# A change to a kernel

A Trainium2 kernel in Tile. Each change is traced through the code before it is run; then its result is given, and at the end why.

## The inputs

From the reference program:

~~~python
D_MODEL = 1024
BATCH = 1
SEQ = 256
DEPTH = 2
HEAD_DIM = 64
A_HEADS = 4
IDX_HEADS = 8
IDX_DIM = 64
DSA_TOPK_MAX = 256
DSA_IDX_SCALE = (IDX_HEADS ** -0.5) * (IDX_DIM ** -0.5)
B_HEADS = 4
MOBA_BLOCK = 256
MOBA_TOPK = 3
MOBA_Q_CHUNK = 64
C_HEADS = 8
Q_BLOCK = 128
D_FF = 2816
ROPE_THETA = 10000.0
RMS_EPS = 1e-6
A_WIDTH = A_HEADS * HEAD_DIM
B_WIDTH = B_HEADS * HEAD_DIM
C_WIDTH = C_HEADS * HEAD_DIM
MIX_WIDTH = A_WIDTH + B_WIDTH + C_WIDTH
IN_SIZES = (A_WIDTH, HEAD_DIM, HEAD_DIM, IDX_HEADS * IDX_DIM, IDX_DIM, IDX_HEADS,
            B_WIDTH, B_WIDTH, B_WIDTH,
            C_WIDTH, C_WIDTH, C_WIDTH, C_HEADS, C_WIDTH)
IN_WIDTH = sum(IN_SIZES)
kernel_name = "hybrid_dsa_moba_fox_macaron"
_drawn_inputs = setup_inputs
def setup_inputs(seed: int = 0) -> dict:
    key = jax.random.key(seed)
    ks = jax.random.split(key, 24)
    def w(k, shape, fan_in):
        return jax.random.normal(k, shape, jnp.float32) * (fan_in ** -0.5)
    def gain(k, shape):
        return 1.0 + 0.05 * jax.random.normal(k, shape, jnp.float32)
    return {
        "x": jax.random.normal(ks[0], (BATCH, SEQ, D_MODEL), jnp.float32),
        "ffn1_norm": gain(ks[1], (DEPTH, D_MODEL)),
        "ffn1_w_gate": w(ks[2], (DEPTH, D_MODEL, D_FF), D_MODEL),
        "ffn1_w_up": w(ks[3], (DEPTH, D_MODEL, D_FF), D_MODEL),
        "ffn1_w_down": w(ks[4], (DEPTH, D_FF, D_MODEL), D_FF),
        "mix_norm": gain(ks[5], (DEPTH, D_MODEL)),
        "w_in": w(ks[6], (DEPTH, D_MODEL, IN_WIDTH), D_MODEL),
        "forget_bias": jax.random.uniform(ks[7], (DEPTH, C_HEADS), jnp.float32, 1.0, 4.0),
        "a_q_norm": gain(ks[8], (DEPTH, HEAD_DIM)),
        "a_k_norm": gain(ks[9], (DEPTH, HEAD_DIM)),
        "b_q_norm": gain(ks[10], (DEPTH, HEAD_DIM)),
        "b_k_norm": gain(ks[11], (DEPTH, HEAD_DIM)),
        "c_q_norm": gain(ks[12], (DEPTH, HEAD_DIM)),
        "c_k_norm": gain(ks[13], (DEPTH, HEAD_DIM)),
        "w_out": w(ks[14], (DEPTH, MIX_WIDTH, D_MODEL), MIX_WIDTH),
        "ffn2_norm": gain(ks[15], (DEPTH, D_MODEL)),
        "ffn2_w_gate": w(ks[16], (DEPTH, D_MODEL, D_FF), D_MODEL),
        "ffn2_w_up": w(ks[17], (DEPTH, D_MODEL, D_FF), D_MODEL),
        "ffn2_w_down": w(ks[18], (DEPTH, D_FF, D_MODEL), D_FF),
    }
def setup_inputs(seed=0):
    import zlib
    import numpy as np
    out = dict(_drawn_inputs(seed))
    spreads = {}
    factors = {'a_q_norm': 6.051,
     'a_k_norm': 5.381,
     'b_q_norm': 6.539,
     'b_k_norm': 7.018,
     'c_q_norm': 6.051,
     'c_k_norm': 5.632}
    for name, (base, spread) in spreads.items():
        noise = np.random.default_rng([zlib.crc32(name.encode()), seed]).standard_normal(out[name].shape)
        drawn = base * np.exp(spread * noise) if base else spread * noise
        out[name] = __import__('jax').numpy.asarray(drawn.astype(out[name].dtype))
    for name, factor in factors.items():
        out[name] = (out[name] * factor).astype(out[name].dtype)
    return out
~~~

## The kernel

This version passes the check below. Parts that the changes do not touch are left out, as marked.

~~~python
import itertools
from contextlib import ExitStack
import numpy as np
import concourse.bass as bass
import concourse.tile as tile
from concourse import mybir
from concourse._compat import with_exitstack
F32 = mybir.dt.float32
F32R = mybir.dt.float32r
I32 = mybir.dt.int32
AF = mybir.ActivationFunctionType
ALU = mybir.AluOpType
AX = mybir.AxisListType
PSUM = bass.MemoryType.PSUM
P = 128
S = 256
D = 1024
KT = D // P
DFF = 2816
NF = DFF // P
DEPTH = 2
HD = 64
TOPK = 64
EPS = 1e-6
NEG = -1e30
IDX_SCALE = (8 ** -0.5) * (64 ** -0.5)
RSQRT_MAGIC = 1597463007.0 - (1 << 22) - (1 << 30)
RAW_BUFS = 5
SPLIT_BUFS = 8
HID_BUFS = 6
DOWN_LAG = 4
OUT_TAIL = 3
HALVES_AHEAD = 2
WARM = 6
BRIDGE = 3
# ... lines 36 to 42 stand in the diff
    m10 d8 m11 d9 v7 e10 o3 f8 f9 e11 h h
    d10 d11 v9 o4 f10 f11
"""
B_TURN, A_ROPE, B_STEP, A_ROOT, A_TURN, SUMS_STEP = 18, 18, 20, 22, 27, 25.2
CHUNKS = [
    ("iq", [(384, 512, 0)]),
    ("ib", [(896, 328, 0), (3272, 8, 328)]),
    ("b", [(1224, 512, 0)]),
    ("a", [(0, 384, 0)]),
    ("ck", [(2248, 512, 0)]),
    ("cq", [(1736, 512, 0)]),
    ("cv", [(2760, 512, 0)]),
    ("cg", [(3280, 512, 0)]),
]
OUT_ORDER = [2, 3, 0, 1, 4, 5, 6, 7]
class Weights:
    def __init__(self, tc, raw_pool, split_pool):
        self.nc = tc.nc
        self.raw_pool, self.split_pool = raw_pool, split_pool
        self.raws, self.units = [], []
        self.raw_tiles, self.split_tiles, self.srcs = {}, {}, {}
# ... lines 64 to 66 left out
    def add_raw(self, shape, parts):
        self.raws.append((shape, parts))
        self.left.append(0)
        return len(self.raws) - 1
    def add_unit(self, raw, view, n, shape):
        self.units.append((raw, view, n, shape))
        self.left[raw] += 1
    def issue(self):
        while self.n_dma < len(self.raws) and self.n_dma < self.n_raw_done + RAW_BUFS:
            shape, parts = self.raws[self.n_dma]
            n = shape[0] * shape[1]
            t = self.raw_pool.tile([P, 2048], F32, name="raw", tag="raw")
            self.raw_tiles[self.n_dma] = t[:, :n].rearrange("p (a b) -> p a b", a=shape[0])
            if self.n_dma >= self.by_hand:
                for i in range(len(parts)):
                    self.load(self.n_dma, i)
            self.n_dma += 1
    def load(self, raw, i):
        at, src = self.raws[raw][1][i]
        self.nc.sync.dma_start(self.raw_tiles[raw][at], src)
    def pump(self, count=1, low=None):
        for _ in range(count):
# ... lines 89 to 94 left out
    def high_tiles(self):
        raw, view, n, shape = self.units[self.n_split]
        src = view(self.raw_tiles[raw])
        h = self.split_pool.tile([P, 1024], F32R, name="wh", tag="wh")
        l = self.split_pool.tile([P, 1024], F32R, name="wl", tag="wl")
        hv = h[:, :n].rearrange("p (a b) -> p a b", a=shape)
        lv = l[:, :n].rearrange("p (a b) -> p a b", a=shape)
        self.split_tiles[self.n_split] = (hv, lv)
        self.srcs[self.n_split] = src
        self.n_split += 1
        return src, hv, lv
    def high(self):
        src, hv, _ = self.high_tiles()
        self.nc.scalar.copy(hv, src)
    def low(self, engine=None):
        hv, lv = self.split_tiles[self.n_low]
        (engine or self.nc.vector).tensor_tensor(lv, self.srcs[self.n_low], hv.bitcast(F32), op=ALU.subtract)
        self.low_done()
    def low_done(self):
        del self.srcs[self.n_low]
# ... lines 115 to 120 left out
    def take(self):
        while self.n_low <= self.n_used:
            self.low()
        r = self.split_tiles.pop(self.n_used)
        self.n_used += 1
        return r
@with_exitstack
def kernel_body(ctx: ExitStack, tc: tile.TileContext, x, ffn1_norm, ffn1_w_gate, ffn1_w_up, ffn1_w_down,
                      mix_norm, w_in, forget_bias, a_q_norm, a_k_norm, b_q_norm, b_k_norm, c_q_norm, c_k_norm,
                      w_out, ffn2_norm, ffn2_w_gate, ffn2_w_up, ffn2_w_down, const, out):
    nc = tc.nc
    cp = ctx.enter_context(tc.tile_pool(name="cp", bufs=1))
    raw_pool = ctx.enter_context(tc.tile_pool(name="raw", bufs=RAW_BUFS))
    split_pool = ctx.enter_context(tc.tile_pool(name="split", bufs=SPLIT_BUFS))
    xp = ctx.enter_context(tc.tile_pool(name="xp", bufs=1))
    hp = ctx.enter_context(tc.tile_pool(name="hp", bufs=HID_BUFS))
    tp = ctx.enter_context(tc.tile_pool(name="tp", bufs=9))
# ... lines 138 to 148 stand in the diff
    cst = cp.tile([P, 644], F32, name="cst")
    ident = cp.tile([P, P], F32, name="ident")
    rows, more_rows = tmp(P)[:16], tmp(P)[:32]
    gT = cp.tile([P, 48], F32, name="gT")
    def load_gains(to, g, eng):
        eng.dma_start(to, g.rearrange("l (k p) -> (l k) p", p=P))
    def turn_gains():
        ps = bank("gu")
        T.transpose(ps[:, :16], rows, ident[:16, :16])
        V.tensor_copy(gT[:, 0:16], ps[:, :16])
    ones = cp.tile([P, P], F32, name="ones")
    G.memset(ones, 1.0)
    minus_half = cp.tile([P, 32], F32, name="minus_half")
    G.memset(minus_half, -0.5)
    G.affine_select(out=ident, in_=ones, pattern=[[-1, P]], compare_op=ALU.is_equal, fill=0.0, base=0,
                    channel_multiplier=1)
    def load_x(mp):
        cols = slice(256 * mp, 256 * mp + 256)
        nc.sync.dma_start(trunk[:, :, cols], x[0].rearrange("(t p) d -> p t d", p=P)[:, :, cols])
    load_x(0)
    load_gains(rows, ffn1_norm, nc.scalar)
    A.activation(tmp(P), ones, AF.Exp)
    def head_gains(l):
        gb = at.tile([P, 6, HD], F32, name="gb", tag="sg")
        for i, g in enumerate((a_q_norm, a_k_norm, b_q_norm, b_k_norm, c_q_norm, c_k_norm)):
            nc.sync.dma_start(gb[:, i], bass.AP(tensor=g.tensor, offset=g.offset + l * HD, ap=[[0, P], [1, HD]]))
        return gb
    W = Weights(tc, raw_pool, split_pool)
    def add_ffn(wg, wu, wd, first=False):
        gsrc, usrc, dsrc = (w.rearrange("(k p) c -> p k c", p=P) for w in (wg, wu, wd))
        rid = {}
        def half(kind, i):
            j = i // 2
            if (kind, j) not in rid:
                if kind == "d":
                    rid[kind, j] = W.add_raw((2, D), [(np.s_[:], dsrc[:, 2 * j:2 * j + 2, :])])
                else:
                    src = gsrc if kind == "g" else usrc
                    src = src[:, :, 256 * j:256 * j + 256]
# ... lines 188 to 211 left out
        for _, cols in CHUNKS:
# ... lines 213 to 235 left out
    for mp in range(2, 4):
        load_x(mp)
    for i in range(2):
        W.load(i, 2)
    load_gains(more_rows[0:16], mix_norm, nc.sync)
    load_gains(more_rows[16:32], ffn2_norm, nc.sync)
# ... lines 242 to 255 left out
    cqa = [at.tile([P, 8, HD], F32, name=f"cqa{t}", tag=f"cqa{t}") for t in range(2)]
    cka = [at.tile([P, 8, HD], F32, name=f"cka{t}", tag=f"cka{t}") for t in range(2)]
    va = [at.tile([P, 8, HD], F32, name=f"va{t}", tag=f"va{t}") for t in range(2)]
    head_of = cp.tile([P, 4, P], F32R, name="head_of")
    lf = at.tile([P, 2, 4, 32], F32, name="lf", tag="lf")
    vA = [at.tile([P, HD], F32, name=f"vA{t}", tag=f"vA{t}") for t in range(2)]
    vB = [at.tile([P, 4, HD], F32, name=f"vB{t}", tag=f"vB{t}") for t in range(2)]
    G.memset(lf, 0.0)
    def mm(o, l, r, start, stop):
        T.matmul(o, l, r, start=start, stop=stop, skip_group_check=True)
    def mm3(o, lhs, rhs, start, stop):
        mm(o, lhs[0], rhs[0], start, False)
        mm(o, lhs[0], rhs[1], False, False)
        mm(o, lhs[1], rhs[0], False, stop)
    def rsqrt(dst, src, per, n, tag):
        y = sm.tile([P, 32], F32, name="y_" + tag, tag="y_" + tag, bufs=1)[:, :n]
        V.tensor_scalar(dst, src, per, EPS, op0=ALU.mult, op1=ALU.add)
        G.tensor_tensor(y, dst, minus_half[:, :n], op=ALU.pow)
        return y
    class Norm:
        def __init__(self, which, l):
            self.col = 16 * which + 8 * l
# ... lines 278 to 301 stand in the diff
            A.activation(tmp(512), trunk[:, t, 512 * c:512 * c + 512], AF.Square,
                         accum_out=self.ss[:, 2 * c + t:2 * c + t + 1])
        def sums(self):
            a = sm.tile([P, 2], F32, name="msq", tag="msq")
# ... lines 306 to 320 stand in the diff
            start, stop)
    def residual(q, ps, factor, cols=slice(0, 512)):
        t, c = q % 2, q // 2
        d = trunk[:, t, 512 * c + cols.start:512 * c + cols.stop]
        V.scalar_tensor_tensor(d, ps, factor, d, op0=ALU.mult, op1=ALU.add)
        return d
    def ffn(norm, nxt, aside=None, first=False):
        hid = {}
        def down(k):
            w = W.take()
            for q in range(4):
                tokens(acc[q], q, hid[k], w, k == 0, False)
            del hid[k]
        def finish(ks):
            ws = [(k, W.take()) for k in ks]
            dst = out[0].rearrange("(t p) d -> p t d", p=P)
            for q in range(4):
                for c in ((0, 512),) if q < 3 else ((0, 256), (256, 512)):
                    c = slice(*c)
                    o = bank("gu")[:, :S] if c.start else acc[q][:, c]
                    if c.start:
                        residual(q, acc[q][:, c], 0.25, c)
                    for k, w in ws:
                        tokens(o, q, hid[k], w, c.start > 0 and k == ks[0], k == ks[-1], c)
                    d = residual(q, o, 0.25, c)
                    at = 512 * (q // 2) + c.start
                    nc.sync.dma_start(dst[:, q % 2, at:at + c.stop - c.start], d)
        class Pair:
            def __init__(self, ws=None):
                self.ws = ws or [[[v[:, k] for k in range(KT)] for v in W.take()] for _ in range(2)]
                self.ps = [bank("gu").rearrange("p (a b) -> p a b", a=2) for _ in range(2)]
            def wide(self, ks):
                for w, ps in zip(self.ws, self.ps):
                    for k in ks:
                        mm(ps, w[0][k], norm.x[:, k], k == 0, False)
            def narrow(self, ks):
                for w, ps in zip(self.ws, self.ps):
                    for k in ks:
                        mm(ps[:, 0], w[1][k], norm.h[:, k], False, k == KT - 1)
            def swapped(self, between):
                for w, ps in zip(self.ws, self.ps):
                    for k in range(KT):
                        mm(ps[:, 0], w[1][k], norm.h[:, k], k == 0, False)
# ... lines 364 to 368 left out
            def both(self, ks=range(KT)):
                self.wide(ks)
                self.narrow(ks)
                return self.ps
        def summed(ps):
            o = tmp(S)
            A.copy(o, ps[:, 1])
            V.tensor_tensor(o, ps[:, 0], o, op=ALU.add)
            return o
        def gated(t_):
            V.tensor_tensor(t_, t_, norm.rb, op=ALU.mult)
            th = tmp(S)
            A.activation(th, t_, AF.Tanh, scale=0.5)
            return t_, th
        def hidden(f, t_, th, u, pumps=1):
            late = f >= NF - 2
            V.tensor_tensor(t_, u, t_, op=ALU.mult)
            hh = hp.tile([P, S], F32R, name="hh", tag="hh")
            hl = hp.tile([P, S], F32R, name="hl", tag="hl")
            (V.tensor_copy if late else A.copy)(hh, t_)
            if not late:
                W.pump(pumps)
            V.tensor_tensor(hl, t_, hh.bitcast(F32), op=ALU.subtract)
            if late:
                W.pump(pumps)
            hid[f] = (hh, hl)
        def silu(t_, th):
            V.scalar_tensor_tensor(t_, th, 1.0, t_, op0=ALU.add, op1=ALU.mult)
            V.tensor_tensor(t_, t_, norm.rb, op=ALU.mult)
        def opening():
            low = [W.high_tiles() for _ in range(2)]
            p0, p1 = (Pair([[[v[:, k, f * P:(f + 1) * P] for k in range(4)] for v in (h, l)] for _, h, l in low])
                      for f in range(2))
            def split(i, m, high, E):
                src, h, l = low[i]
                ks = slice(2 * m, 2 * m + 2)
                high(h[:, ks], src[:, ks])
                E.tensor_tensor(l[:, ks], src[:, ks], h[:, ks].bitcast(F32), op=ALU.subtract)
            def wide(i, k):
                for p in (p0, p1):
                    mm(p.ps[i], p.ws[i][0][k], norm.x[:, k], k == 0, False)
# ... lines 410 to 452 stand in the diff
            src, h, _ = W.high_tiles()
            G.tensor_copy(h, src)
            W.high()
            W.low()
            W.low()
            squares(1)
            high = [W.take() for _ in range(2)]
            for f, p in enumerate((p0, p1)):
                for w, u in zip(p.ws, high):
                    for part, v in zip(w, u):
                        part.extend(v[:, k, f * P:(f + 1) * P] for k in range(4))
            return p0, p1
        lo, hi = range(KT // 2), range(KT // 2, KT)
        if first:
            p0, p1 = opening()
        else:
            p0, p1 = Pair(), Pair()
            p0.wide(lo)
            norm.half(1)
            p0.narrow(lo)
            p1.both(lo)
        W.pump()
        norm.sums()
        (g0, u0), (g1, u1) = p0.both(hi), p1.ps
        W.pump()
        g0, u0 = summed(g0), summed(u0)
        W.pump()
        p1.wide(hi)
        norm.broadcast(first)
        p1.narrow(hi)
        W.pump()
        t_, th = gated(g0)
# ... lines 485 to 488 left out
        acc = [bank("acc") for _ in range(4)]
# ... lines 490 to 531 left out
        ks = list(range(NF - DOWN_LAG, NF))
        return tail(acc, hid, ks, 0.25, nxt) if nxt else finish(ks)
    def tail(acc, rhs, ks, factor, make_norm, late=None):
# ... lines 535 to 559 left out
    def mixer_tables(l):
        gb = head_gains(l)
        for i in range(4):
# ... lines 563 to 567 left out
            G.tensor_tensor(tab[:, i, 0], cs[:, :, 0:64], gs, op=ALU.mult)
            G.tensor_tensor(tab[:, i, 1, :, 0:32], cs[:, :, 64:96], gs[:, :, 32:64], op=ALU.mult)
            G.tensor_tensor(tab[:, i, 1, :, 32:64], cs[:, :, 96:128], gs[:, :, 0:32], op=ALU.mult)
        G.tensor_tensor(gc, gb[:, 4], gb[:, 5], op=ALU.mult)
        G.tensor_scalar(gc, gc, HD ** -0.5, None, op0=ALU.mult)
    def mixer(l, norm, nxt):
        side, count = [], itertools.count()
        step = [0]
        def at_step(n, fn):
            side.append((n, next(count), fn))
# ... lines 578 to 584 left out
        def rope(x, ta, tb, E=G):
            n = x.shape[1]
            bc = lambda a: a[:, None, :].to_broadcast([P, n, a.shape[1]])
            b = tp.tile([P, S], F32, name="swapped", tag="swapped", bufs=2)
            b = heads(b[:, :n * HD], n)
            G.tensor_tensor(b[:, :, 0:32], x[:, :, 32:64], bc(tb[:, 0:32]), op=ALU.mult)
            G.tensor_tensor(b[:, :, 32:64], x[:, :, 0:32], bc(tb[:, 32:64]), op=ALU.mult)
            E.tensor_tensor(x, x, bc(ta), op=ALU.mult)
            E.tensor_tensor(x, x, b, op=ALU.add)
        def scale_heads(dst, x, rs):
            n = dst.shape[1]
            wide = x.to_broadcast([P, n, HD]) if x.shape[1] < n else x
            G.tensor_tensor(dst, wide, rs[:, :, None].to_broadcast([P, n, HD]), op=ALU.mult)
        def squares(ps, t, n):
            sq = tmp(64 * n)
            A.activation(sq, ps, AF.Square, scale=norm.r[:, t:t + 1])
            return heads(sq, n)
        def square_sums(ss, sq):
            V.tensor_reduce(ss, sq, axis=AX.X, op=ALU.add)
        def head_rs(ss, n, tag):
            return rsqrt(ss, ss, 1.0 / HD, n, tag)
        def minus(rs, n, tag):
            m = sm.tile([P, 32], F32, name="minus_" + tag, tag="minus_" + tag, bufs=1)[:, :n]
            G.tensor_scalar(m, rs, -1.0, None, op0=ALU.mult)
            return m
# ... lines 610 to 624 stand in the diff
                mm(b[:, cols], q[rows_], k[rows_], start, True)
        st = {}
        def post_iq(ps):
            rot = [[hp.tile([P, S], F32, name="iqr", tag="hl") for _ in range(2)] for t in range(2)]
            for t in range(2):
                for jj in range(2):
                    evac(rot[t][jj], ps[t][:, jj * S:(jj + 1) * S], t)
                    rope(heads(rot[t][jj], 4), cs[:, t, 0:64], cs[:, t, 64:128], V)
            def turn_iq(jj):
                if jj == 0:
                    st["iqT"] = at.tile([P, 4, S], F32, name="iqT", tag="kT")
                pairs_T(st["iqT"][:, 2 * jj:2 * jj + 2], [rot[t][jj] for t in range(2)])
            for jj in range(2):
                at_step(8 + jj, lambda jj=jj: turn_iq(jj))
        def post_ib(ps):
            ss = sm.tile([P, 2, 4], F32, name="ssbq", tag="ss")
            st["iw"] = at.tile([P, 2, 8], F32, name="iw", tag="iw")
# ... lines 642 to 644 left out
            rot = [hp.tile([P, S], F32, name="bqr", tag="hl") for _ in range(2)]
            ikd = [at.tile([P, 2, HD], F32, name=f"ikd{t}", tag=f"kd{t}") for t in range(2)]
# ... lines 647 to 649 left out
            for t in range(2):
                x = small[t][:, None, 0:64]
                rope(x, cs[:, t, 0:64], cs[:, t, 64:128], V)
                V.tensor_copy(ikd[t], x.to_broadcast([P, 2, HD]))
                V.tensor_tensor(fg[:, t], small[t][:, 72:80], fb[:, l], op=ALU.add)
                V.tensor_scalar(st["iw"][:, t], small[t][:, 64:72], IDX_SCALE, None, op0=ALU.mult)
            sq = []
            for t in range(2):
                evac(rot[t], ps[t][:, 72:328], t)
                sq.append(squares(ps[t][:, 72:328], t, 4))
                rope(heads(rot[t], 4), tab[:, 2, 0, t], tab[:, 2, 1, t])
            def bq_norm():
                for t in range(2):
                    square_sums(ss[:, t], sq[t])
                st["rb"] = minus(head_rs(ss.rearrange("p t h -> p (t h)"), 8, "bq"), 8, "b")
            at_step(9, bq_norm)
            def bq_turn():
                st["bqT"] = at.tile([P, 2, S], F32, name="bqT", tag="qs")
                pairs_T(st["bqT"], rot)
            at_step(B_TURN, bq_turn)
            def log_sigmoid():
                A.activation(la, fg, AF.Abs)
                A.activation(la, la, AF.Exp, scale=-1.0)
                A.activation(la, la, AF.Ln, bias=1.0)
                A.activation(small[0][:, 0:1], ones[:, 0:1], AF.Exp)
            at_step(SUMS_STEP - 3, log_sigmoid)
            def forget():
                for t in range(2):
                    V.scalar_tensor_tensor(lf[:, t, :, 0:8], fg[:, t, None, :].to_broadcast([P, 4, 8]), 0.0,
                                           la[:, t, None, :].to_broadcast([P, 4, 8]), op0=ALU.min, op1=ALU.subtract)
            at_step(SUMS_STEP - 2, forget)
            st["ikT"] = at.tile([P, 1, S], F32, name="ikT", tag="ikT")
            at_step(10, lambda: pairs_T(st["ikT"], [d.rearrange("p a b -> p (a b)") for d in ikd]))
            def index(t):
                n = P * (t + 1)
                per = 4 // (t + 1)
                bs = [[bank("acc") for _ in range(2)] for _ in range(t + 1)]
                for j in range(4):
                    i = j % per
                    products(bs[j // per], slice(i * n, (i + 1) * n), st["iqT"][:, j, t * P:(t + 1) * P],
                             st["ikT"][:, 0, :n], i == 0)
                sc = st["score"][t]
                for g, pair in enumerate(bs):
                    rl = [tmp(512) for _ in pair]
                    for r, b in zip(rl, pair):
                        A.activation(r, b, AF.Relu)
                    for i in range(per):
                        for e in range(2):
                            h = 2 * (g * per + i) + e
                            V.scalar_tensor_tensor(sc, rl[e][:, i * n:(i + 1) * n], st["iw"][:, t, h:h + 1],
                                                   st["cmask"][t] if h == 0 else sc, op0=ALU.mult, op1=ALU.add)
            def index_begin():
                st["score"] = [at.tile([P, P * (t + 1)], F32, name=f"score{t}", tag=f"score{t}") for t in range(2)]
                st["cmask"] = [causal[:, 0:P], causal[:, P:]]
# ... lines 704 to 706 left out
            def topk():
                m8 = [sm.tile([P, 8], F32, name="m8", tag="m8") for t in range(2)]
                for t in range(2):
                    V.max(out=m8[t], in_=st["score"][t])
                for t in range(2):
                    V.match_replace(out=st["score"][t], in_to_replace=m8[t], in_values=st["score"][t],
                                    imm_value=-3e38)
            def amask():
                am = at.tile([P, 3 * P], F32, name="amask", tag="amask")
                V.tensor_scalar(am[:, P:2 * P], st["score"][1][:, 0:P], -2e38, None, op0=ALU.is_gt)
                for t in range(2):
                    V.scalar_tensor_tensor(am[:, 2 * t * P:(2 * t + 1) * P], st["score"][t][:, t * P:(t + 1) * P],
                                           -2e38, future, op0=ALU.is_gt, op1=ALU.max)
                V.tensor_scalar(am, am, NEG, None, op0=ALU.mult)
                st["amask"] = am
# ... lines 722 to 724 left out
            def cumsum():
                b = bank("acc")[:, :S]
                mm(b, lf[:, 0].rearrange("p a b -> p (a b)"), tri, True, False)
                mm(b[:, P:], lf[:, 1].rearrange("p a b -> p (a b)"), tri[:, :P], False, True)
                fs = st["fs"] = at.tile([P, S], F32R, name="fs", tag="fs")
                A.activation(fs, b, AF.Copy, scale=-1.0)
# ... lines 731 to 735 left out
        def post_a(ps):
# ... lines 737 to 759 left out
            def a_turn():
                st["aqT"] = at.tile([P, 2, S], F32, name="aqT", tag="qs")
                st["akT"] = at.tile([P, 1, S], F32, name="akT", tag="ikT")
# ... lines 763 to 765 left out
        def post_b(ps):
# ... lines 767 to 781 left out
            def bk_turn():
                st["bkT"] = at.tile([P, 2, S], F32, name="bkT", tag="kT")
# ... lines 784 to 786 left out
            def qk_b(kind, h):
                return st["bqT"][:, h // 2], st["bkT"][:, h // 2]
            run_heads([("B", h) for h in range(4)], qk_b, "acc", lambda i, fn: at_step(B_STEP + i, fn))
        c_ss = at.tile([P, 2, 2, 8], F32, name="c_ss", tag="c_ss")
        def c_sums(i, dst, ps, when):
            sq = []
            for t in range(2):
                evac(dst[t], heads(ps[t], 8), t)
                sq.append(squares(ps[t], t, 8))
# ... lines 796 to 799 left out
        def post_ck(ps):
            c_sums(0, cka, ps, 21)
        def post_cq(ps):
            c_sums(1, cqa, ps, 25)
            for t in range(2):
                q = cqa[t]
                G.tensor_tensor(q, q, gc[:, None, :].to_broadcast([P, 8, HD]), op=ALU.mult)
            def c_norm():
                rs = head_rs(c_ss.rearrange("p i t h -> p (i t h)"), 32, "c")
                for t in range(2):
                    for i, d in enumerate((cka, cqa)):
# ... lines 811 to 815 left out
                evac(va[t], heads(ps[t], 8), t)
        def post_cg(ps):
            hr = sm.tile([P, 2], F32, name="hr", tag="hr")
            V.tensor_scalar(hr, norm.r, 0.5, None, op0=ALU.mult)
            sg = at.tile([P, 2, 512], F32, name="sg", tag="sg")
            for t in range(2):
                A.activation(sg[:, t], ps[t], AF.Tanh, scale=hr[:, t:t + 1])
            st["sg"] = sg
        def run_heads(hs, qk, tag, emit=None):
            pj, pt, op, sums, bs = {}, {}, {}, {}, {}
            blocks = ((slice(0, P), slice(0, P), slice(0, P)), (slice(P, 3 * P), slice(P, S), slice(0, S)))
            def scores(i):
                kind, h = hs[i]
                if h % 2:
                    return
                q, k = qk(kind, h)
                pair = bs[i], bs[i + 1] = bank(tag), bank(tag)
                if kind == "C":
                    for cols, _, ks in blocks:
                        products(pair, cols, head_of[:, h // 2], st["fs"][:, ks], cols.start == 0)
                for cols, qs, ks in blocks:
                    products(pair, cols, q[:, qs], k[:, ks], kind != "C" and cols.start == 0)
            def masks(i):
                kind, h = hs[i]
                b = bs.pop(i)
                mask = st["amask"] if kind == "A" else causal
                s = tmp(3 * P)
                nm = sm.tile([P, 2], F32, name="nm", tag="nm")
                for t, c in enumerate((slice(0, P), slice(P, 3 * P))):
                    scale = -1.0
                    if kind != "C":
                        col = (5 * t if kind == "A" else 4 * t) + h
                        scale = st["r" + kind.lower()][:, col:col + 1]
                    V.tensor_tensor_reduce(s[:, c], b[:, c], mask[:, c], scale, 3e38, op0=ALU.add, op1=ALU.min,
                                           accum_out=nm[:, t:t + 1])
                pj[i] = (s, nm)
            def exps(i):
                s, nm = pj[i]
                p = pp.tile([P, 3 * P], F32, name="p", tag="p", bufs=P_BUFS)
                sums[i] = sm.tile([P, 2], F32, name="sums", tag="ri", bufs=P_BUFS)
                for t, c in enumerate((slice(0, P), slice(P, 3 * P))):
                    A.activation(p[:, c], s[:, c], AF.Exp, bias=nm[:, t:t + 1], scale=-1.0,
                                 accum_out=sums[i][:, t:t + 1])
                pj[i] = p
            def divide(i):
                p, r = pj[i], sums.pop(i)
                half = (0.5, ALU.mult) if hs[i][0] == "C" else (None,)
                V.reciprocal(r, r)
# ... lines 864 to 876 stand in the diff
                    return
                b = op[i // 2] = bank(tag)[:, :S]
                ds = [pt.pop(i - 1), pt.pop(i)]
                for t in range(2):
                    qs = slice(t * P, S)
                    for j, d in enumerate(ds):
                        v = vA[t] if kind == "A" else (vB if kind == "B" else va)[t][:, h - 1 + j]
                        mm(b[HD * j:HD * (j + 1), qs], v, d[:, 2 * t * P:2 * P + t * P], t == 0, t == 1)
            def outT(i):
                kind, h = hs[2 * i]
                k = dict(A=0, B=2, C=4)[kind] + h // 2
                b = op.pop(i)
                E = V
                if kind == "C":
                    o = tmp(S)
                    V.scalar_tensor_tensor(o, st["gate"][:, h // 2], 1.0, b, op0=ALU.add, op1=ALU.mult)
                    b, E = o, G
                if k < 6:
                    hh = hp.tile([P, S], F32R, name="oh", tag="hh")
                    hl = hp.tile([P, S], F32R, name="ol", tag="hl")
                else:
                    both = tp.tile([P, 512], F32R, name="ohl", tag="tmp")
                    hh, hl = both[:, :S], both[:, S:]
                A.copy(hh, b)
                oT[k] = (hh, hl)
                E.tensor_tensor(hl, b, hh.bitcast(F32), op=ALU.subtract)
            if emit is None:
                return scores, masks, exps, divide, flip, values, outT
            for fn, whens in ((scores, (-0.5, -0.5, -0.5, -0.5)), (masks, (-0.4, 0.5, 1.5, 2.5)),
                              (exps, (0.25, 1.25, 2.8, 2.9)), (divide, (0.9, 1.4, 3.8, 3.9)),
                              (flip, (2.6, 2.7, 5.6, 5.7)), (values, (6.3, 6.3, 6.3, 6.3)), (outT, (6.8, 6.9))):
                for i, when in enumerate(whens):
                    emit(when, lambda fn=fn, i=i: fn(i))
        oT = {}
        posts = dict(iq=post_iq, ib=post_ib, a=post_a, b=post_b, ck=post_ck, cq=post_cq, cv=post_cv, cg=post_cg)
        for name, cols in CHUNKS:
            n = sum(c[1] for c in cols)
            ps = [bank("gu") for _ in range(2)]
            for u in range(4):
                w = W.take()
                for kk in range(2):
                    k = 2 * u + kk
                    for t in range(2):
                        ts = slice(t * P, (t + 1) * P)
                        mm3(ps[t][:, :n], (norm.h[:, k, ts], norm.l[:, k, ts]), [v[:, kk] for v in w],
                            k == 0, k == KT - 1)
                    if name == "iq" and k == 0:
                        norm.half(1)
                if name == "iq" and u == 1:
                    norm.sums()
                step[0] += 1
                run_side()
                W.pump(2 if name == "iq" else 1)
            posts[name](ps)
# ... lines 931 to 936 stand in the diff
            todo += [(j, hf) for j in range(HALVES_AHEAD, 8 - OUT_TAIL) for hf in range(2)]
            w = {}
            for j, hf in todo:
                if hf == 0:
                    w[j] = W.take()
                for q in (2 * hf, 2 * hf + 1):
                    tokens(acc[q], q, oT[OUT_ORDER[j]], w[j], j == 0, False)
                if hf == 1:
                    del w[j]
                    W.pump()
                yield
# ... lines 948 to 973 stand in the diff
                todo[word[0]](int(word[1:] or 0))
        do(AC_ORDER)
        for _ in halves:
            raise AssertionError
        return tail(acc, oT, OUT_ORDER[8 - OUT_TAIL:], 1.0, nxt, do)
    def before_mixer(l):
        if l == 0:
            V.memset(causal[:, P:2 * P], 0.0)
            for t in range(2):
                V.tensor_scalar(causal[:, 2 * t * P:(2 * t + 1) * P], future, NEG, None, op0=ALU.mult)
            A.copy(head_of, cst[:, 640:644, None].to_broadcast([P, 4, P]))
        mixer_tables(l)
    warm = bank("gu")
    def warm_up(n, begin=False):
        for i in range(n):
            mm(warm[:, :P], ones, ones, begin and i == 0, i == n - 1)
    warm_up(WARM, True)
    norm = Norm(0, 0)
    turn_gains()
    for l in range(DEPTH):
        norm = ffn(norm, lambda: Norm(1, l), lambda: before_mixer(l), l == 0)
        norm = mixer(l, norm, lambda: Norm(2, l))
        norm = ffn(norm, (lambda: Norm(0, l + 1)) if l + 1 < DEPTH else None)
# ... lines 997 to 999 left out
def _constants(np):
    inv = (1.0 / np.power(10000.0, np.arange(0, HD, 2, dtype=np.float64) / HD)).astype(np.float32)
    ang = np.arange(S, dtype=np.float32)[:, None] * inv[None, :]
# ... lines 1003 to 1008 left out
def kernel(**inputs):
# ... lines 1010 to 1014 left out
    for name in _INS + ["const"]:
        a = _constants(np) if name == "const" else np.ascontiguousarray(inputs[name])
        arrays[f"in_{name}_dram"] = a
        args.append(nc.dram_tensor(f"in_{name}_dram", a.shape, mybir.dt.from_np(a.dtype),
                                   kind="ExternalInput").ap())
    args.append(nc.dram_tensor("out_0_dram", (1, S, D), F32, kind="ExternalOutput").ap())
# ... lines 1021 to 1024 left out
~~~

## The check

Each version is built for the chip and then run in the instruction-level simulator with its race detector on. The run must end, and the outputs must be finite and agree with the reference within bounds. A version can fail by a data race, a semaphore race, a deadlock, NaN or inf, wrong values, a read of memory that it has not written, or a refusal by the build. The simulator fills memory that was never written with NaN and refuses most reads of bytes that still belong to an earlier tile. Tile gives a tile its slot at its first write; tiles of one tag take their slots in the order in which the code first writes them, while other ready work may be reordered; a deadlock over slots is found when the kernel is built.

## Change 1, to the kernel above

~~~diff
--- before.py
+++ after.py
@@ -36,7 +36,7 @@
 P_BUFS = 6
 AC_ORDER = """
     s0 s2 m0 e0 m1 c0 e1 m2 d0 m3 e2 d1 h h
-    s4 c1 e3 f0 f1 m4 m5 d2 g0 g1 d3 e4 h
+    s4 c1 e3 f0 f1 m4 m5 d2 g d3 e4 h
     v1 s6 e5 f2 f3 o0 m6 d4 m7 d5 h
     v3 e6 o1 f4 f5 e7 s8 h h
     m8 d6 m9 d7 v5 e8 o2 f6 f7 e9 s10 h h
@@ -138,11 +138,28 @@
     sm = ctx.enter_context(tc.tile_pool(name="sm", bufs=4))
     at = ctx.enter_context(tc.tile_pool(name="at", bufs=1))
     pp = ctx.enter_context(tc.tile_pool(name="pp", bufs=4))
-    psum = ctx.enter_context(tc.tile_pool(name="psum", bufs=4, space=PSUM))
+    psum = ctx.enter_context(tc.tile_pool(name="psum", bufs=1, space=PSUM))
     ctx.enter_context(tc.manual_schedule())
     V, A, G, T = nc.vector, nc.scalar, nc.gpsimd, nc.tensor
+    banks = {tag: psum.tile([P, 4, 512], F32, name="ps_" + tag) for tag in ("gu", "acc")}
+    in_turn = dict.fromkeys(banks, 0)
     def bank(tag):
-        return psum.tile([P, 512], F32, name="ps_" + tag, tag=tag)
+        i = in_turn[tag]
+        in_turn[tag] = (i + 1) % 4
+        return banks[tag][:, i]
+    def two(tag):
+        in_turn[tag] += in_turn[tag] % 2
+        i = in_turn[tag] % 4
+        in_turn[tag] = (i + 2) % 4
+        return banks[tag][:, i:i + 2]
+    def turn(ps, i, src):
+        for e in range(2):
+            r = slice(64 * e, 64 * e + 64)
+            T.transpose(ps[:, e, 64 * i:64 * i + 64], src[r], ident[r, r])
+    def turned(ps, i, n):
+        return ps[:, :, 64 * i:64 * (i + n)].rearrange("p e (b j) -> p b e j", j=64)
+    def by_half(ap):
+        return ap.rearrange("p (b e j) -> p b e j", e=2, j=64)
     def tmp(n):
         return tp.tile([P, 512], F32, name="tmp", tag="tmp")[:, :n]
     trunk = xp.tile([P, 2, D], F32, name="trunk")
@@ -278,24 +295,23 @@
             self.x = xp.tile([P, KT, 2, S], F32R, name="xhl", tag="xhl")
             self.h, self.l = self.x[:, :, 0], self.x[:, :, 1]
             self.ss = sm.tile([P, 4], F32, name="ss4", tag="ss4")
-        def high(self, m, src):
-            A.activation(self.h[:, m], src, AF.Copy, scale=gT[:, self.col + m:self.col + m + 1])
-        def low(self, m, src):
-            V.scalar_tensor_tensor(self.l[:, m], src, gT[:, self.col + m:self.col + m + 1],
-                                   self.h[:, m].bitcast(F32), op0=ALU.mult, op1=ALU.subtract)
-        def turn(self, mp):
-            ps = bank("acc").rearrange("p (m s) -> p m s", m=2)
-            for t in range(2):
-                for i in range(2):
-                    T.transpose(ps[:, i, t * P:(t + 1) * P], trunk[:, t, (2 * mp + i) * P:(2 * mp + i + 1) * P], ident)
+        def turn(self, ms):
+            ps = two("acc")
+            for i, m in enumerate(ms):
+                for t in range(2):
+                    turn(ps, 2 * i + t, trunk[:, t, m * P:(m + 1) * P])
             return ps
+        def parts(self, ms, ps):
+            for i, m in enumerate(ms):
+                A.activation(by_half(self.h[:, m]), turned(ps, 2 * i, 2), AF.Copy,
+                             scale=gT[:, self.col + m:self.col + m + 1])
+            for i, m in enumerate(ms):
+                V.scalar_tensor_tensor(by_half(self.l[:, m]), turned(ps, 2 * i, 2),
+                                       gT[:, self.col + m:self.col + m + 1], by_half(self.h[:, m].bitcast(F32)),
+                                       op0=ALU.mult, op1=ALU.subtract)
         def half(self, c):
-            ps = [self.turn(2 * c + i) for i in range(2)]
-            srcs = [(4 * c + i, ps[i // 2][:, i % 2]) for i in range(4)]
-            for m, src in srcs:
-                self.high(m, src)
-            for m, src in srcs:
-                self.low(m, src)
+            ms = range(4 * c, 4 * c + 4)
+            self.parts(ms, self.turn(ms))
             for t in range(2):
                 self.squares(t, c)
         def squares(self, t, c):
@@ -306,15 +322,15 @@
             V.tensor_tensor(a, self.ss[:, 0:2], self.ss[:, 2:4], op=ALU.add)
             self.r = rsqrt(a, a, 1.0 / D, 2, "n")
         def broadcast(self, more=False):
-            ps = bank("acc")
-            for t in range(2):
-                T.transpose(ps[:, t * P:(t + 1) * P], self.r[:, t:t + 1].to_broadcast([P, P]), ident)
+            ps = two("acc")
+            for t in range(2):
+                turn(ps, t, self.r[:, t:t + 1].to_broadcast([P, P]))
             if more:
-                T.transpose(ps[:, S:S + 32], more_rows, ident[:32, :32])
+                T.transpose(ps[:, 0, S:S + 32], more_rows, ident[:32, :32])
             self.rb = xp.tile([P, S], F32, name="rb", tag="rb")
-            A.copy(self.rb, ps[:, :S])
+            A.copy(by_half(self.rb), turned(ps, 0, 2))
             if more:
-                A.copy(gT[:, 16:48], ps[:, S:S + 32])
+                A.copy(gT[:, 16:48], ps[:, 0, S:S + 32])
     def tokens(o, q, hid, w, start, stop, cols=slice(0, 512)):
         t, c = q % 2, q // 2
         mm3(o, [h[:, t * P:(t + 1) * P] for h in hid], [v[:, 0, 512 * c + cols.start:512 * c + cols.stop] for v in w],
@@ -410,43 +426,31 @@
             def narrow(i, k):
                 for p in (p0, p1):
                     mm(p.ps[i][:, 0], p.ws[i][1][k], norm.h[:, k], False, False)
-            def turn(mp):
-                ps = []
-                for m in (2 * mp, 2 * mp + 1):
-                    ps.append(bank("acc")[:, :S])
-                    for t in range(2):
-                        T.transpose(ps[-1][:, t * P:(t + 1) * P], trunk[:, t, m * P:(m + 1) * P], ident)
-                return ps
-            def parts(mp, ps):
-                for i in range(2):
-                    norm.high(2 * mp + i, ps[i])
-                for i in range(2):
-                    norm.low(2 * mp + i, ps[i])
             def squares(c):
                 for t in range(2):
                     norm.squares(t, c)
-            xT = turn(0)
+            xT = norm.turn((0, 1))
             warm_up(BRIDGE)
             for m in range(2):
                 ks = (2 * m, 2 * m + 1)
-                parts(m, xT)
+                norm.parts(ks, xT)
                 split(0, m, G.tensor_copy, V)
                 split(1, m, A.copy, G)
                 for k in ks:
                     wide(0, k)
                 if m:
-                    xT = turn(2)
+                    xT = norm.turn((4, 5))
                 for k in ks:
                     narrow(0, k)
                 if m:
                     squares(0)
-                    parts(2, xT)
-                xT = turn(2 * m + 1)
+                    norm.parts((4, 5), xT)
+                xT = norm.turn((4 * m + 2, 4 * m + 3))
                 for k in ks:
                     wide(1, k)
                 for k in ks:
                     narrow(1, k)
-            parts(3, xT)
+            norm.parts((6, 7), xT)
             for _ in range(2):
                 W.low_done()
                 W.take()
@@ -610,15 +614,12 @@
         def evac(dst, ps, t, scale=None):
             A.activation(dst, ps, AF.Copy, scale=norm.r[:, t:t + 1])
         def pairs_T(dst, xs):
+            ps = two("acc")
             n = dst.shape[1]
-            for j in range(0, n, 2):
-                m = min(2, n - j)
-                ps = bank("acc")
-                for i in range(m):
-                    for t in range(2):
-                        T.transpose(ps[:, i * S + t * P:i * S + (t + 1) * P],
-                                    xs[t][:, (j + i) * P:(j + i + 1) * P], ident)
-                A.copy(dst[:, j:j + m], ps[:, :m * S].rearrange("p (h s) -> p h s", h=m))
+            for i in range(n):
+                for t in range(2):
+                    turn(ps, 2 * i + t, xs[t][:, i * P:(i + 1) * P])
+            A.copy(by_half(dst.rearrange("p h s -> p (h s)")), turned(ps, 0, 2 * n))
         def products(bs, cols, q, k, start):
             for e, b in enumerate(bs):
                 rows_ = slice(HD * e, HD * (e + 1))
@@ -864,13 +865,16 @@
                 for t, c in enumerate((slice(0, P), slice(P, 3 * P))):
                     (V if emit else G).tensor_scalar(p[:, c], p[:, c], r[:, t:t + 1], half[0], ALU.mult, *half[1:])
             def flip(i):
-                b = bank(tag)
-                for j in range(3):
-                    T.transpose(b[:, j * P:(j + 1) * P], pj[i][:, j * P:(j + 1) * P], ident)
-                d = pp.tile([P, 3 * P], F32, name="pT", tag="pT")
-                (A.copy if emit or i % 2 else V.tensor_copy)(d, b[:, :3 * P])
-                pt[i] = d
-                del pj[i]
+                if i % 2 == 0:
+                    return
+                ps = two(tag)
+                for e in range(2):
+                    p = pj.pop(i - 1 + e)
+                    for j in range(3):
+                        turn(ps, 3 * e + j, p[:, j * P:(j + 1) * P])
+                for e in range(2):
+                    d = pt[i - 1 + e] = pp.tile([P, 3 * P], F32, name="pT", tag="pT")
+                    (A.copy if emit or e else V.tensor_copy)(by_half(d), turned(ps, 3 * e, 3))
             def values(i):
                 kind, h = hs[i]
                 if h % 2 == 0:
@@ -931,6 +935,7 @@
         while side:
             step[0] += 1
             run_side()
+        in_turn["acc"] = 0
         acc = [bank("acc") for _ in range(4)]
         def out_halves():
             todo = [(j, 0) for j in range(HALVES_AHEAD)] + [(j, 1) for j in range(HALVES_AHEAD)]
@@ -948,26 +953,28 @@
         halves = out_halves()
         late_sb = xp.tile([P, 3, 4, S], F32, name="cT", tag="xhl")
         st["gate"] = late_sb[:, 2]
-        def turned(b, dst, src, E):
-            for i in range(2):
-                for t in range(2):
-                    T.transpose(b[:, i * S + t * P:i * S + (t + 1) * P], src(t, i), ident)
-            (E.copy if E is A else E.tensor_copy)(dst, b.rearrange("p (a b) -> p a b", a=2))
+        spare = banks["acc"][:, 2:4]
         def c_T(g):
-            for i, src, E in ((0, cqa, A), (1, cka, V)):
-                flat = [x.rearrange("p h d -> p (h d)") for x in src]
-                turned(acc[2 + i], late_sb[:, i, 2 * g:2 * g + 2],
-                       lambda t, j: flat[t][:, (2 * g + j) * P:(2 * g + j + 1) * P], E)
-        def gate_T(g):
-            turned(acc[2 + g], late_sb[:, 2, 2 * g:2 * g + 2],
-                   lambda t, j: st["sg"][:, t, (2 * g + j) * P:(2 * g + j + 1) * P], A)
+            for i, src in enumerate((cqa, cka)):
+                for j in range(2):
+                    for t in range(2):
+                        flat = src[t].rearrange("p h d -> p (h d)")
+                        turn(spare, 4 * i + 2 * j + t, flat[:, (2 * g + j) * P:(2 * g + j + 1) * P])
+            for i, copy in enumerate((A.copy, V.tensor_copy)):
+                copy(by_half(late_sb[:, i, 2 * g:2 * g + 2].rearrange("p h s -> p (h s)")), turned(spare, 4 * i, 4))
+        def gate_T():
+            for j in range(4):
+                for t in range(2):
+                    turn(spare, 2 * j + t, st["sg"][:, t, j * P:(j + 1) * P])
+            for j in (0, 2):
+                A.copy(by_half(late_sb[:, 2, j:j + 2].rearrange("p h s -> p (h s)")), turned(spare, 2 * j, 4))
         def qk_ac(kind, h):
             if kind == "A":
                 return st["aqT"][:, h // 2], st["akT"][:, 0]
             return late_sb[:, 0, h // 2], late_sb[:, 1, h // 2]
         hs = [("A", h) for h in range(4)] + [("C", h) for h in range(8)]
         scores, masks, exps, divide, flip, values, outT = run_heads(hs, qk_ac, "gu")
-        todo = dict(s=scores, m=masks, e=exps, d=divide, f=flip, v=values, o=outT, c=c_T, g=gate_T,
+        todo = dict(s=scores, m=masks, e=exps, d=divide, f=flip, v=values, o=outT, c=c_T, g=lambda _: gate_T(),
                     h=lambda _: next(halves))
         def do(text):
             for word in text.split():
~~~

### Trace

1. Hunks in order.
 - `AC_ORDER`: `g0 g1` becomes one `g`.
 - Pools: eight one-bank PSUM tiles become two tiles `[P, 4, 512]`, `ps_gu` and `ps_acc`. `bank` and the new `two` hand out slices from the counter `in_turn`. `turn`, `turned` and `by_half` are new.
 - `Norm.turn`, `parts`, `half`, `broadcast`: pairs of `acc` banks, transposes split into 64-row halves.
 - `opening`: uses `norm.turn` and `norm.parts`.
 - `pairs_T`: one `two("acc")`.
 - `flip`: even calls return, odd calls take `two(tag)` for two heads.
 - `in_turn["acc"] = 0` comes before the four accumulators.
 - `c_T` and `gate_T`: write `spare`, `acc` banks 2 and 3.

2. Helper layout. `turn` writes `ps[:, e, 64*i:64*i+64]` from `src[64e:64e+64]`, a `[64,128]` block becoming `[128,64]`, with `ident[r, r]` on the same partitions. Element j of half e of block b lies in bank e, column 64b+j. `turned` gives `p b e j` and `by_half` puts it at 128b+64e+j, which is the old order. Eight units fill 512 columns. The two row tiles go to different banks, as the Trainium skill's PSUM page requires. Evacuation reads cross two banks; the advanced details page allows one instruction to read several. Both engines are VectorE or ScalarE, with one PSUM input each.

3. Space and tags. Two tiles of 4 x 2048 = 8192 bytes make 16384 bytes per partition, all of PSUM. Each has its own name, `ps_gu` and `ps_acc`, like `cst` and `ident`, which also carry no tag.

4. `opening`. Blocks turned are (0,1), then `4*0+2` = (2,3), then (4,5), then (6,7). `parts` consumes (0,1), (2,3), (4,5), (6,7), in step. `acc` pairs are 0-1, 2-3, 0-1, 2-3, each evacuated before its reuse in code order. `broadcast` takes 0-1; its `more` block sits at columns 256 to 287 of the even bank, beyond the 128 used by two units. This agrees.

5. Warm bank. `warm` is `gu` 0 and `turn_gains` has `gu` 1; `p0` gets 2-3 and `p1` gets 0-1. `warm_up(BRIDGE)` is written before the first `wide`, whose k == 0 matmul starts afresh. Nobody reads `warm` there. Closed by `k == 0`.

6. `acc` in the first ffn and its tail: after `broadcast` the counter is 2, so the accumulators are 2,3,0,1. A pair for `half(0)` is then 2-3, the two c = 0 accumulators. The tail's order is in left-out lines; this closes only as far as the printed counter shows.

7. `acc` for the B heads. With even start y, `scores` takes y,y+1 and y+2,y+3. `flip(1)` at B_STEP+2.7 takes y,y+1, after `masks` at -0.4 and 0.5. If `cumsum` takes y+2 near 25.2 (its scheduling line is left out), `flip(3)` at 25.7 rounds up to y,y+1, whose flip data was copied at once. `values` at 26.3 then takes y+2 and y+3. Nothing live is hit.

8. `spare`. After the reset `acc` is banks 0..3. The first two `h` write accumulators 0 and 1; the third `h`, the first to touch 2 and 3, follows `c0`, `c1` and `g`. `c_T` uses units 0..7 and has ScalarE and VectorE reading the same two banks. Would they collide? They lie in one tensor, where Tile serializes same-bank accesses of two engines. `gate_T` destinations j = 0 and 2 match units 0..3 and 4..7.

9. `gu` in the `AC_ORDER` phase. `two` no longer obtains a slot that a release has freed: it takes whatever index is next, and dependency tracking only keeps program order. Is every bank it takes dead in program order? The printed counts before this phase are pairs: `warm` with `turn_gains`, each `Pair`, each chunk. Start at even x, called 0:
 - `s0`: bs0=0, bs1=1. `s2`: bs2=2, bs3=3. Counter 0.
 - `m0`..`m3` read all four.
 - `s4`: bs4=0, bs5=1. Counter 2.
 - `f1`: `two` gives 2-3, dead. Counter 0.
 - `m4 m5` read 0 and 1.
 - `v1`: `op[0]` = bank 0. Counter 1.
 - `s6`: bs6=1, bs7=2. Counter 3.
 - `f3`: `in_turn[tag] += in_turn[tag] % 2` gives 4, `i` = 0, so banks 0-1.
 
10. Who still needs banks 0 and 1? The line is `v1 s6 e5 f2 f3 o0 m6 ...`. `outT(0)` reads `op.pop(0)`, bank 0 columns 0..255, after `f3`. `masks(6)` reads bs6, bank 1 columns 0..383, after `f3`. `flip(3)` has written units 0..5, columns 0..383, in both banks for all 128 partitions. So `o0` stores transposed probabilities of A heads 2 and 3 instead of the outputs of heads 0 and 1, and `m6` takes such probabilities for a C head's scores.

11. Could an odd x, through a left-out `gu` allocation, save it? Then `s0`=1,2; `s2`=3,0; `s4`=1,2; counter 3. `f1` rounds to 0-1 and hits bs4 in bank 1, which `m4` reads only afterwards. The start parity does not matter.

12. What kind of failure follows? The overwriting transposes are on TensorE after the matmuls, and later readers wait for them, so program order is kept. bs6 was written from rows 0-63 and the e=1 transpose into bank 1 comes from rows 64-127: a row-tile pair with queue order only, which Tile does not guard. But bs7 and then the e=0 transpose stand between them, and the TensorE page says matmuls start and end in program order. A bank-conflict report is possible. No cycle arises over the PSUM banks, since no slot is awaited there. The bytes read were all written and are finite: probabilities at most near 1, so the later exp stays finite.

13. Weighing. Layout, `acc` use and operands hold where printed. The alignment skip in `two("gu")` overwrites live score and output banks under either parity. Attention A heads 0-1 and C head 2 should come out wrong and reach the output through the projection. Forecast: finite wrong values, with a row-tile bank conflict as the lesser possibility.

Verdict before the run: it gives wrong values (chance of passing: 4 in 100).

### Result

The version was refused by the build.

~~~text
AssertionError: scalar_tensor_tensor: in0 lowers to [[2048, 128], [64, 2], [512, 2], [1, 64]], which has 3 free dimensions of more than one element; the compiler back end takes at most two besides the partition dimension (contiguous dimensions merge: slice or rearrange the operand so that they do, or issue one scalar_tensor_tensor per outer index) (the compiler back end: "ScalarTensorTensor instruction requires 2D or 3D inputs")
  line 1001, in kernel_body: norm = ffn(norm, lambda: Norm(1, l), lambda: before_mixer(l), l == 0)
  line 471, in ffn: p0, p1 = opening()
  line 436, in opening: norm.parts(ks, xT)
  line 309, in parts: V.scalar_tensor_tensor(by_half(self.l[:, m]), turned(ps, 2 * i, 2),
~~~

## Trying a fix

The refusal concerns in0 of the `scalar_tensor_tensor` in `parts`. `turned(ps, 2 * i, 2)` gives two blocks 64 columns apart, two halves 512 apart and 64 elements: three free dimensions that cannot merge, where two are allowed. The change set this off by spreading each block over two banks. One call per block leaves `[512, 2]` and `[1, 64]`; no other printed `scalar_tensor_tensor` reads `turned`. Behind it stands the `gu` overlap of steps 9 and 10. At `f3`, `op[0]`, bs6 and bs7 hold three banks and the flip needs two, so `o0` must come before it. Even then an odd counter makes `two` round onto bs6. Scores and values therefore also take aligned pairs, which keeps the paired flips and needs no parity from left-out lines.

~~~diff
--- before.py
+++ after.py
@@ -38,5 +38,5 @@
     s0 s2 m0 e0 m1 c0 e1 m2 d0 m3 e2 d1 h h
     s4 c1 e3 f0 f1 m4 m5 d2 g d3 e4 h
-    v1 s6 e5 f2 f3 o0 m6 d4 m7 d5 h
+    v1 s6 e5 o0 f2 f3 m6 d4 m7 d5 h
     v3 e6 o1 f4 f5 e7 s8 h h
     m8 d6 m9 d7 v5 e8 o2 f6 f7 e9 s10 h h
@@ -307,7 +307,10 @@
                              scale=gT[:, self.col + m:self.col + m + 1])
             for i, m in enumerate(ms):
-                V.scalar_tensor_tensor(by_half(self.l[:, m]), turned(ps, 2 * i, 2),
-                                       gT[:, self.col + m:self.col + m + 1], by_half(self.h[:, m].bitcast(F32)),
-                                       op0=ALU.mult, op1=ALU.subtract)
+                for t in range(2):
+                    ts = slice(t * P, (t + 1) * P)
+                    V.scalar_tensor_tensor(by_half(self.l[:, m, ts]), turned(ps, 2 * i + t, 1),
+                                           gT[:, self.col + m:self.col + m + 1],
+                                           by_half(self.h[:, m, ts].bitcast(F32)),
+                                           op0=ALU.mult, op1=ALU.subtract)
         def half(self, c):
             ms = range(4 * c, 4 * c + 4)
@@ -831,5 +834,6 @@
                     return
                 q, k = qk(kind, h)
-                pair = bs[i], bs[i + 1] = bank(tag), bank(tag)
+                ps = two(tag)
+                pair = bs[i], bs[i + 1] = ps[:, 0], ps[:, 1]
                 if kind == "C":
                     for cols, _, ks in blocks:
@@ -880,5 +884,5 @@
                 if h % 2 == 0:
                     return
-                b = op[i // 2] = bank(tag)[:, :S]
+                b = op[i // 2] = two(tag)[:, 0, :S]
                 ds = [pt.pop(i - 1), pt.pop(i)]
                 for t in range(2):
~~~

Each subtraction now has two free dimensions. In `gu`, `v1` takes 0-1, `s6` takes 2-3, `o0` frees 0-1 and `f3` reuses them; every later pair is likewise dead at its reuse. For the B heads, `values(3)` lands on the flip banks already copied. The risks are a limit on the three-dimensional `tensor_copy` reads, a row-tile conflict, and allocations in left-out lines. Passing is somewhat more likely than not. Chance of passing: 66 in 100.

The patched version passed the check.

The run confirms that the build now accepts `parts` and that the patched version passes, though not on a chip. The patch cures the refusal. No run tested the `gu` hunks alone. "`o0` must come before it" is too strong: moving `s6` to a place behind `f3` and `o0` would also leave the flip two free banks. Given up are `o0` behind `f3`, and a second bank reserved, unused, by each `values` pair.

## Why change 1 failed

The rule comes from the message: `scalar_tensor_tensor` takes at most two free dimensions after merging. In the order e, b, j the last two would merge into contiguous columns, but in b, e, j the bank step stands between b and j. The old `low` was protected by its `src`, a plain 256-column slice with one free dimension. The `A.activation` just before carries the same kind of view and was built, so the limit is not one on every instruction.

On a chip. The build refuses this version, so no program exists and nothing reaches a chip.

The trace in hindsight. Step 2 left out the deciding count. It wrote out the order `p b e j`, then closed the operands with "Both engines are VectorE or ScalarE, with one PSUM input each". Engine, memory and bank span were checked; the number of free dimensions that survive merging was assumed harmless, although the strides can be computed from `[P, 4, 512]` and `turned`. Step 13's "operands hold where printed" is therefore false, and a build refusal was never weighed.

Steps 9 to 11 recount correctly: `f3` takes `gu` banks 0-1 while `o0` and `m6` still need them. No run showed that second fault, because the build stopped first and the patched version removes both together.

Step 12 leaves the row-tile conflict open: the TensorE page has matmuls start and end in order and still lets those of different row tiles overlap.

To carry over. When a change gives an operand a new view, across PSUM banks or not, write its step and count list, merge what is contiguous, and count the free dimensions for each instruction that takes it. A view that `activation` accepts may be refused for `scalar_tensor_tensor`, which takes at most two.
